# Encoder layer with bidirectional state-space scan, differential attention and gated feed-forward

A Trainium2 kernel in Tile, and a series of changes to it. Each change is traced through the code, then its result is given.

The kernel computes one encoder layer over 512 tokens of width 1024: four groups of a bidirectional state-space scan, eight differential attention heads, an output projection, and a gated feed-forward of 22 blocks, with two layer norms. Weight chunks stream through `wload` into the three-slot tag `raw`, and `wprep` splits each into a float32r high part on ScalarE and a residual on VectorE, so that `mm3` can form three TensorE products per pair. All Python loops are unrolled, and `weave` places matmul units of the next block between the steps of the current one. PSUM results come from `bank`, which hands out tiles of tags such as `mm`, `x`, `ps` and `e`. The framework derives every semaphore from reads and writes of tiles, gives a tile a slot of its tag at its first write, and frees the slot after the tile's last access.

## The inputs

The reference program's inputs, by name, type and shape:

~~~text
x: float32 [1, 512, 1024]
w_in: float32 [1, 1024, 6160]
lambda_q1: float32 [1, 64]
lambda_k1: float32 [1, 64]
lambda_q2: float32 [1, 64]
lambda_k2: float32 [1, 64]
subln_w: float32 [1, 128]
conv_w: float32 [1, 5, 2048]
conv_b: float32 [1, 2048]
dt_bias_fwd: float32 [1, 16]
dt_bias_bwd: float32 [1, 16]
a_log_fwd: float32 [1, 16]
a_log_bwd: float32 [1, 16]
d_skip: float32 [1, 16]
ssm_norm_w: float32 [1, 1024]
w_out: float32 [1, 2048, 1024]
ln1_g: float32 [1, 1024]
ln1_b: float32 [1, 1024]
w_gate: float32 [1, 1024, 2816]
w_up: float32 [1, 1024, 2816]
w_down: float32 [1, 2816, 1024]
ln2_g: float32 [1, 1024]
ln2_b: float32 [1, 1024]
~~~

## The kernel

This version passes the check below.

~~~python
import math
from contextlib import ExitStack, contextmanager
import concourse.bass as bass
import concourse.tile as tile
from concourse import mybir
from concourse._compat import with_exitstack
F32 = mybir.dt.float32
R32 = mybir.dt.float32r
AF = mybir.ActivationFunctionType
ALU = mybir.AluOpType
P = 128
NWARM = 2
S = 512
NT = 4
D = 1024
KT = 8
NG = 4
NH = 16
HEADS = 8
FT = 22
ALPHA = 2.0 ** 0.25
LAMBDA_INIT = 0.8 - 0.6 * math.exp(-0.3 * 0)
EPS = 1e-5
N_IN = 48
I_OUT = N_IN
I_FF = I_OUT + 16
I_DN = I_FF + 2 * FT
N_W = I_DN + FT
OUT_ORDER = [4, 5, 6, 7, 0, 1, 2, 3]
M_LE, M_GE, M_GT, M_LT, M_ONE, M_HM, M_RM, N_M = 0, 128, 256, 384, 512, 640, 656, 660
N_C = 1024
V_BIAS, V_ALOG, V_DSK, V_LAM, N_V = 0, 32, 64, 80, 336
P_CW, P_CB, P_SUB, P_NW, N_P = 0, 80, 96, 97, 105
@with_exitstack
def encoder(ctx, tc, xt, xs, wall, wdt, consts, masks, vecs, pvec, lnv, out):
    nc = tc.nc
    V, A, G, T = nc.vector, nc.scalar, nc.gpsimd, nc.tensor
    PSUM = bass.MemoryType.PSUM
    cp = ctx.enter_context(tc.tile_pool(name="cp", bufs=1))
    wp = ctx.enter_context(tc.tile_pool(name="wp", bufs=3))
    xtp = ctx.enter_context(tc.tile_pool(name="xtp", bufs=1))
    psm = ctx.enter_context(tc.tile_pool(name="psm", bufs=1, space=PSUM))
    banks = {"mm": (psm, 2), "x": (psm, 2)}
    def bank(tag, name):
        pool, n = banks[tag]
        return pool.tile([P, 512], F32, tag=tag, name=name, bufs=n)
    @contextmanager
    def phase_banks(**tags):
        with tc.tile_pool(name="psp", bufs=1, space=PSUM) as pool:
            for t, n in tags.items():
                banks[t] = (pool, n)
            yield
    def weave(steps, units, bare=0):
        n, done = len(steps) - bare, 0
        for i, s in enumerate(steps):
            s()
            upto = min(i + 1, n) * len(units) // n
            for u in units[done:upto]:
                u()
            done = upto
    cst = cp.tile([P, N_C], F32, name="cst")
    vec = cp.tile([P, N_V], F32, name="vec")
    pv = cp.tile([P, N_P], F32, name="pv")
    mhalf = cp.tile([P, 4], F32, name="mhalf")
    lam = cp.tile([P, 2], F32, name="lam")
    nlam = cp.tile([P, 1], F32, name="nlam")
    V.memset(mhalf, -0.5)
    wcache = {}
    AHEAD = 2
    def wload(i):
        raw = wp.tile([P, 1024], F32, tag="raw", name=f"wr{i}")
        nc.sync.dma_start(raw, wall[i])
        return raw
    def wprep(i, raw=None, h=None, l=None):
        raw = wload(i) if raw is None else raw
        if h is None:
            h = wp.tile([P, 1024], R32, tag="wh", name=f"wh{i}")
            l = wp.tile([P, 1024], R32, tag="wl", name=f"wl{i}")
        A.copy(h, raw)
        V.tensor_tensor(l, raw, h.bitcast(F32), op=ALU.subtract)
        wcache[i] = (h, l)
    def wget(i, ahead=None):
        for j in range(i, min(N_W, i + 1 + (AHEAD if ahead is None else ahead))):
            if j not in wcache:
                wprep(j)
        return wcache[i]
    xh = xtp.tile([P, KT, S], R32, tag="xh", name="xh")
    xl = xtp.tile([P, KT, S], R32, tag="xl", name="xl")
    qkv = ExitStack()
    qp_ = [qkv.enter_context(tc.tile_pool(name="qkv", bufs=1))]
    eps_ = ExitStack()
    ep = eps_.enter_context(tc.tile_pool(name="ep", bufs=1))
    msk = ep.tile([P, N_M], F32, name="msk")
    with tc.tile_pool(name="xraw", bufs=1) as xr:
        wd = xr.tile([P, KT, 16], F32, name="wd")
        wdp = xr.tile([P, KT, 32], R32, name="wdp")
        nc.sync.dma_start(wd, wdt)
        raws, wraw = [], []
        for k in range(KT):
            r = xr.tile([P, S], F32, tag=f"r{k}", name=f"xraw{k}")
            nc.sync.dma_start(r, xt[k])
            raws.append(r)
            if k == 1:
                wraw.append(wload(0))
        nc.sync.dma_start(cst[:, 896:1024], consts[:, 896:1024])
        wraw.append(wload(1))
        nc.sync.dma_start(pv, pvec)
        nc.sync.dma_start(msk, masks)
        wraw.append(wload(2))
        nc.sync.dma_start(cst[:, 0:896], consts[:, 0:896])
        nc.gpsimd.dma_start(vec, vecs[None, :].broadcast_to([P, N_V]))
        A.copy(wdp[:, :, 0:16], wd)
        V.tensor_tensor(wdp[:, :, 16:32], wd, wdp[:, :, 0:16].bitcast(F32), op=ALU.subtract)
        dps = bank("x", "dps")
        warm = xr.tile([P, S], F32, name="warm")
        G.memset(warm, 0.0)
        for i in range(NWARM):
            T.matmul(dps[0:32], warm[:, 0:32], warm, start=i == 0, stop=False)
        for k in range(KT):
            A.copy(xh[:, k], raws[k])
            (G if k in (3, 6) else V).tensor_tensor(xl[:, k], raws[k], xh[:, k].bitcast(F32), op=ALU.subtract)
            if k == 1:
                wprep(0, wraw[0])
        wprep(1, wraw[1])
        for k in range(KT):
            T.matmul(dps[0:32], wdp[:, k], xh[:, k], start=False, stop=False)
            T.matmul(dps[0:32], wdp[:, k], xl[:, k], start=False, stop=k == KT - 1)
        dts = ep.tile([32, S], F32, name="dts")
        A.copy(dts, dps[0:32])
        wprep(2, wraw[2])
    dist = cst[:, 0:896]
    ident = cst[:, 896:1024]
    mLE = msk[:, M_LE:M_LE + 128]
    mGE = msk[:, M_GE:M_GE + 128]
    mGT = msk[:, M_GT:M_GT + 128]
    mLT = msk[:, M_LT:M_LT + 128]
    ones = msk[:, M_ONE:M_ONE + 128]
    hmask = msk[:, M_HM:M_HM + 16]
    rk0, rk1 = msk[:, M_RM:M_RM + 1], msk[:, M_RM + 1:M_RM + 2]
    rm0, rm1 = msk[:, M_RM + 2:M_RM + 3], msk[:, M_RM + 3:M_RM + 4]
    V.tensor_scalar(pv[:, 0:P_SUB], pv[:, 0:P_SUB], 0.5, None, op0=ALU.mult)
    def mm3(o, pairs, first=True, last=True):
        n = len(pairs)
        for i, (ah, al, bh, bl) in enumerate(pairs):
            T.matmul(o, ah, bh, start=first and i == 0, stop=False)
            T.matmul(o, ah, bl, start=False, stop=False)
            T.matmul(o, al, bh, start=False, stop=last and i == n - 1)
    def col_units(i, name, done, step=2):
        st = {}
        def unit(k0):
            if k0 == 0:
                st["o"] = bank("mm", name)
                st["w"] = [w.rearrange("p (k c) -> p k c", k=KT) for w in wget(i)]
            h, l = st["w"]
            mm3(st["o"], [(h[:, k], l[:, k], xh[:, k], xl[:, k]) for k in range(k0, k0 + step)],
                first=k0 == 0, last=k0 + step == KT)
            if k0 + step == KT:
                done(st["o"])
        return [lambda k0=k0: unit(k0) for k0 in range(0, KT, step)]
    def row_units(i, name, tag, done):
        st = {}
        def unit(tp, tt, kh):
            if (tp, tt, kh) == (0, 0, 0):
                w0, w1 = wget(i, 2), wget(i + 1, 1)
                st["w"] = [[w.rearrange("p (k c) -> p k c", k=4) for w in ww] for ww in (w0, w1)]
            if (tt, kh) == (0, 0):
                st["o"] = bank(tag, f"{name}{tp}")
            t = 2 * tp + tt
            sl = slice(t * P, (t + 1) * P)
            h, l = st["w"][kh]
            mm3(st["o"][:, tt * 256:(tt + 1) * 256],
                [(xh[:, 4 * kh + k, sl], xl[:, 4 * kh + k, sl], h[:, k], l[:, k]) for k in range(4)],
                first=kh == 0, last=kh == 1)
            if (tt, kh) == (1, 1):
                done(tp, st["o"])
        return [lambda a=(tp, tt, kh): unit(*a) for tp in range(2) for tt in range(2) for kh in range(2)]
    sps = ExitStack()
    def conv_units(g, sp, co):
        def conv_done(c, key, tag):
            def done(o):
                w = pv[:, P_CW + 5 * c:P_CW + 5 * c + 5]
                a = sp.tile([P, S], F32, tag="cacc", name=f"ca_{key}{g}")
                A.activation(a, o, AF.Identity, scale=w[:, 2:3], bias=pv[:, P_CB + c:P_CB + c + 1])
                r = sp.tile([P, S], F32, tag="c" + key, name=f"co_{key}{g}")
                for k in (0, 1, 3, 4):
                    s = k - 2
                    lo, hi = max(0, -s), min(S, S - s)
                    V.scalar_tensor_tensor(a[:, lo:hi], o[:, lo + s:hi + s], w[:, k:k + 1], a[:, lo:hi],
                                           op0=ALU.mult, op1=ALU.add)
                A.activation(r, a, AF.Tanh)
                V.scalar_tensor_tensor(r, r, 1.0, a, op0=ALU.add, op1=ALU.mult)
                co[key, g] = r
            return done
        i0 = 6 * g
        u = col_units(i0, f"pB{g}", conv_done(8 + g, "B", "B"))
        for j in range(2):
            u += col_units(i0 + 1 + j, f"px{g}{j}", conv_done(2 * g + j, f"x{j}", "x"))
        u += col_units(i0 + 3, f"pC{g}", conv_done(12 + g, "C", "C"))
        return u
    sp = sps.enter_context(tc.tile_pool(name="sp", bufs=2))
    co = {}
    first_units = conv_units(0, sp, co)
    dtv = ep.tile([P, 2, NT, NH], F32, name="dtv")
    ex = ep.tile([P, 384], F32, name="ex")
    dd = ep.tile([P, 2, 64], F32, name="dd")
    lhsE = ep.tile([P, S], R32, name="lhsE")
    vals = ep.tile([P, S], F32, name="vals")
    idr = ep.tile([P, P], R32, name="idr")
    off = ep.tile([P, 2, P], R32, name="off")
    def decay_steps(dp):
        fl = lambda t: t.rearrange("p d t h -> p (d t h)")
        small = lambda n: dp.tile([P, 128], F32, name=n)
        y = dp.tile([P, 2, NT, NH], F32, name="y")
        yf = fl(y)
        na, e, u, lu, ru = (small(n) for n in ("na", "e", "u", "lu", "ru"))
        expa = dp.tile([P, 32], F32, name="expa")
        ld = dp.tile([P, 2, NT, NH], F32, name="ld")
        dA = dp.tile([P, 2, NT, NH], F32, name="dA")
        W1 = dp.tile([P, NT, 2, 2, 2, NH], F32, name="W1")
        W2 = dp.tile([P, NT, 2, 2, 2, NH], F32, name="W2")
        T1 = dp.tile([P, S], F32, name="T1")
        def s0():
            dtt = bank("x", "dtt")
            for t in range(NT):
                T.transpose(dtt[:, t * 32:(t + 1) * 32], dts[:, t * P:(t + 1) * P], ident[:32, :32])
            bias = vec[:, V_BIAS:V_BIAS + 32].rearrange("p (d h) -> p d h", d=2)
            dt3 = dtt[:, 0:128].rearrange("p (t q h) -> p t q h", q=2, h=NH)
            dt2 = dp.tile([P, NT, NH], F32, name="dt2")
            V.tensor_copy(dt2, dt3[:, :, 1])
            V.tensor_tensor(dt2, dt3[:, :, 0], dt2, op=ALU.add)
            for d in range(2):
                V.tensor_tensor(y[:, d], dt2, bias[:, d, None, :].broadcast_to([P, NT, NH]), op=ALU.add)
            V.scalar_tensor_tensor(na, yf, -1.0, yf, op0=ALU.mult, op1=ALU.min)
            A.activation(e, na, AF.Exp)
            A.activation(expa, vec[:, V_ALOG:V_ALOG + 32], AF.Exp)
            V.tensor_scalar(u, e, 1.0, None, op0=ALU.add)
            A.activation(lu, u, AF.Ln)
            V.tensor_scalar(na, u, -1.0, None, op0=ALU.add)
            V.tensor_tensor(e, e, na, op=ALU.subtract)
            V.reciprocal(ru, u)
            V.tensor_tensor(e, e, ru, op=ALU.mult)
            V.scalar_tensor_tensor(lu, yf, 0.0, lu, op0=ALU.max, op1=ALU.add)
            V.tensor_tensor(fl(dtv), lu, e, op=ALU.add)
            V.tensor_scalar(u, fl(dtv), math.exp(-20.0), None, op0=ALU.max)
            A.activation(lu, u, AF.Ln)
            V.tensor_scalar(na, yf, 20.0, 0.0, op0=ALU.add, op1=ALU.min)
            V.tensor_tensor(fl(ld), lu, na, op=ALU.add)
            ea3 = expa.rearrange("p (d h) -> p d h", d=2)
            for d in range(2):
                V.scalar_tensor_tensor(dA[:, d], dtv[:, d], -1.0,
                                       ea3[:, d, None, :].broadcast_to([P, NT, NH]),
                                       op0=ALU.mult, op1=ALU.mult)
            G.memset(W2.rearrange("p a b c d e -> p (a b c d e)"), 0.0)
            for d in range(2):
                src = dA[:, d, :, None, :].broadcast_to([P, NT, 2, NH])
                V.tensor_scalar(W1[:, :, d, 0], src, 1.0, None, op0=ALU.mult)
                V.tensor_scalar(W1[:, :, d, 1], src, -1.0, None, op0=ALU.mult)
                V.tensor_scalar(W2[:, :, d, 1], ld[:, d, :, None, :].broadcast_to([P, NT, 2, NH]),
                                1.0, None, op0=ALU.mult)
            V.tensor_copy(idr, ident)
            for d, m in ((0, mGT), (1, mLT)):
                V.tensor_scalar(off[:, d], m, -(2.0 ** 100), None, op0=ALU.mult)
        def s1():
            cum = bank("ps", "cum")
            dAf = dA.rearrange("p d t h -> p d (t h)")
            for j, (m, d) in enumerate(((mLE, 0), (mGT, 0), (mGE, 1), (mLT, 1))):
                T.matmul(cum[:, j * 64:(j + 1) * 64], m, dAf[:, d], start=True, stop=True)
            T.matmul(cum[:, 256:384], ones, fl(dA), start=True, stop=True)
            A.activation(ex, cum[:, 0:384], AF.Exp)
            exd = ex[:, 0:256].rearrange("p (d k c) -> p d k c", d=2, k=2)
            V.tensor_tensor(dd, exd[:, :, 1], dtv.rearrange("p d t h -> p d (t h)"), op=ALU.mult)
            pe = bank("ps", "pe")
            w1 = W1.rearrange("p t d k q h -> p t d (k q h)")
            w2 = W2.rearrange("p t d k q h -> p t d (k q h)")
            for t in range(NT):
                for d in range(2):
                    o = pe[64 * d:64 * d + 64, t * P:(t + 1) * P]
                    T.matmul(o, w1[:, t, d], mLE if d == 0 else mGE, start=True, stop=False)
                    T.matmul(o, w2[:, t, d], ident, start=False, stop=True)
            Hh = dp.tile([P, S], R32, name="Hh")
            Lo = dp.tile([P, S], R32, name="Lo")
            A.copy(Hh, pe)
            V.tensor_tensor(Lo, pe, Hh.bitcast(F32), op=ALU.subtract)
            V.tensor_scalar(T1, Hh.bitcast(F32), rm0, None, op0=ALU.mult)
            V.scalar_tensor_tensor(T1, Lo.bitcast(F32), rm1, T1, op0=ALU.mult, op1=ALU.add)
            V.tensor_scalar(lhsE, T1, rk1, rk0, op0=ALU.mult, op1=ALU.add)
            V.tensor_scalar(vals, T1, rk0, rk1, op0=ALU.mult, op1=ALU.add)
        def s2():
            lsc = T1[:, 0:64]
            for j in range(2):
                a0 = vec[:, V_LAM + 128 * j:V_LAM + 128 * j + 64]
                a1 = vec[:, V_LAM + 128 * j + 64:V_LAM + 128 * j + 128]
                V.tensor_tensor_reduce(out=lsc, in0=a0, in1=a1, scale=1.0, scalar=0.0,
                                       op0=ALU.mult, op1=ALU.add, accum_out=lam[:, j:j + 1])
            A.activation(lam, lam, AF.Exp)
            V.tensor_tensor(nlam, lam[:, 1:2], lam[:, 0:1], op=ALU.subtract)
            V.tensor_scalar(nlam, nlam, -LAMBDA_INIT, None, op0=ALU.add)
        return s0, s1, s2
    ssd_banks = phase_banks(e=2, ps=2)
    ssd_banks.__enter__()
    u = first_units
    with tc.tile_pool(name="dtp", bufs=1, side="right") as dp:
        s0, s1, s2 = decay_steps(dp)
        s0()
        for f in u[:8]:
            f()
        s1()
        for f in u[8:]:
            f()
        s2()
    ea = ex[:, 0:256].rearrange("p (d k t h) -> p d k t h", d=2, k=2, t=NT)
    et = ex[:, 256:384].rearrange("p (d t h) -> p d t h", d=2, t=NT)
    mxs = ExitStack()
    mxp = [mxs.enter_context(tc.tile_pool(name="mxs", bufs=1, side="right"))]
    mixh, mixl = [None] * 16, [None] * 16
    def put_mix(j, src, w):
        h = mixh[j] = mxp[0].tile([P, S], R32, tag=f"mh{j}", name=f"mixh{j}")
        l = mixl[j] = mxp[0].tile([P, S], R32, tag=f"ml{j}", name=f"mixl{j}")
        A.activation(h, src, AF.Copy, scale=w)
        V.scalar_tensor_tensor(l, src, w, h.bitcast(F32), op0=ALU.mult, op1=ALU.subtract)
    bc = lambda a, n: a[:, :, None].broadcast_to([P, 4, n])
    h4 = lambda a: a.rearrange("p (h c) -> p h c", h=4)
    TO = (1, 2, 0, 3)
    def scan_steps(g):
        cT, bT, x0, x1 = (co[k, g] for k in ("C", "B", "x0", "x1"))
        sx, H, Ms, yb, gg = {}, {}, {}, {}, {}
        szs = {}
        ssq = sp.tile([P, NT], F32, tag="ssq", name=f"ssq{g}")
        gs = slice(4 * g, 4 * g + 4)
        sls = [slice(t * P, (t + 1) * P) for t in range(NT)]
        def zdone(tp, o):
            sz = sp.tile([P, S], F32, tag="sz", name=f"sz{g}{tp}", bufs=3)
            A.activation(sz, o, AF.Tanh, scale=0.5)
            V.scalar_tensor_tensor(sz, sz, 1.0, o, op0=ALU.add, op1=ALU.mult)
            szs[tp] = sz
        def tr(t):
            b = bank("ps", f"tr{g}{t}")
            for j, src in enumerate((bT, x0, x1)):
                T.transpose(b[:, j * P:(j + 1) * P], src[:, sls[t]], ident)
            r = sx[t] = sp.tile([P, 384], F32, tag="sx", name=f"sx{g}{t}", bufs=5)
            A.copy(r, b[:, 0:384])
        def state(t):
            b = bank("ps", f"st{g}{t}")
            for d in range(2):
                if t == (3, 0)[d]:
                    continue
                xd = sp.tile([P, 256], F32, tag="xd", name=f"xd{g}{t}{d}", bufs=3)
                V.tensor_tensor(h4(xd), h4(sx[t][:, 128:384]),
                                bc(dd[:, d, t * NH + 4 * g:t * NH + 4 * g + 4], 64), op=ALU.mult)
                T.matmul(b[:, d * 256:(d + 1) * 256], sx[t][:, 0:128], xd, start=True, stop=True)
            if t in (0, 3):
                d = 0 if t == 0 else 1
                h = H[d, (1, 2)[d]] = sp.tile([P, 256], F32, tag="hst", name=f"h{g}{t}", bufs=7)
                A.copy(h, b[:, d * 256:(d + 1) * 256])
                return None
            r = sp.tile([P, S], F32, tag="sst", name=f"sst{g}{t}")
            A.copy(r, b)
            return r
        def recur(d, t, src):
            n = t + 1 if d == 0 else t - 1
            h = H[d, n] = sp.tile([P, 256], F32, tag="hst", name=f"h{g}{t}{d}", bufs=7)
            G.tensor_tensor(h4(h), h4(H[d, t]), bc(et[:, d, t, gs], 64), op=ALU.mult)
            G.tensor_tensor(h, h, src[:, d * 256:(d + 1) * 256], op=ALU.add)
        def states():
            state(0)
            state(3)
        def states2():
            s1, s2 = state(1), state(2)
            recur(0, 1, s1)
            recur(1, 2, s2)
            recur(0, 2, s2)
            recur(1, 1, s1)
        def decay(t):
            rE = sp.tile([P, 4, P], R32, tag="rE", name=f"rE{g}{t}")
            G.tensor_tensor(rE, vals[:, None, sls[t]].broadcast_to([P, 4, P]), bc(hmask[:, gs], P), op=ALU.mult)
            Ls = []
            for d in range(2):
                b = bank("e", f"e{g}{t}{d}")
                T.matmul(b, idr, off[:, d, None, :].broadcast_to([P, 4, P]), start=True, stop=False)
                T.matmul(b, lhsE[64 * d:64 * d + 64, sls[t]],
                         rE[64 * d:64 * d + 64].rearrange("p h l -> p (h l)"), start=False, stop=True)
                L = sp.tile([P, 4, P], F32, tag=f"L{d}", name=f"L{g}{t}{d}", bufs=3 - d)
                A.activation(L.rearrange("p h l -> p (h l)"), b, AF.Exp)
                Ls.append(L)
            yb[t] = b = bank("ps", f"yd{g}{t}")
            T.matmul(b[:, 256:384], bT[:, sls[t]], cT[:, sls[t]], start=True, stop=True)
            V.tensor_tensor(Ls[0], Ls[0], Ls[1], op=ALU.add)
            V.tensor_tensor(Ls[0], Ls[0], b[:, None, 256:384].broadcast_to([P, 4, P]), op=ALU.mult)
            Ms[t] = Ls[0]
        def outp(t):
            b, M = yb[t], Ms[t]
            xs_ = sx[t][:, 128:384]
            for h in range(4):
                T.matmul(b[:, h * 64:(h + 1) * 64], M[:, h], xs_[:, 64 * h:64 * h + 64], start=True, stop=True)
            yo = bank("x", f"yo{g}{t}")
            yy = sp.tile([P, 256], F32, tag="yy", name=f"yy{g}{t}")
            G.tensor_tensor(h4(yy), h4(xs_), bc(vec[:, V_DSK + 4 * g:V_DSK + 4 * g + 4], 64), op=ALU.mult)
            V.tensor_tensor(yy, yy, b[:, 0:256], op=ALU.add)
            ds = [d for d in range(2) if (d, t) in H]
            for d in ds:
                T.matmul(yo[:, d * 256:(d + 1) * 256], cT[:, sls[t]], H[d, t], start=True, stop=True)
            tmp = sp.tile([P, 2, 4, 64], F32, tag="yt", name=f"yt{g}{t}", bufs=1)
            d0, d1 = ds[0], ds[-1] + 1
            V.tensor_tensor(tmp[:, d0:d1], yo[:, d0 * 256:d1 * 256].rearrange("p (d h c) -> p d h c", h=4, c=64),
                            ea[:, d0:d1, 0, t, gs][:, :, :, None].broadcast_to([P, d1 - d0, 4, 64]), op=ALU.mult)
            for d in ds:
                G.tensor_tensor(yy, yy, tmp[:, d].rearrange("p h c -> p (h c)"), op=ALU.add)
            r = gg[t] = sp.tile([P, 256], F32, tag="gg", name=f"gg{g}{t}", bufs=5)
            G.tensor_tensor(r, yy, szs[t // 2][:, (t % 2) * 256:(t % 2) * 256 + 256], op=ALU.mult)
            A.activation(yy, r, AF.Square, accum_out=ssq[:, t:t + 1])
        def tail():
            V.tensor_scalar(ssq, ssq, 1.0 / 1024.0, EPS, op0=ALU.mult, op1=ALU.add)
            G.tensor_tensor(ssq, ssq, mhalf[:, 0:4], op=ALU.pow)
            V.tensor_scalar(ssq, ssq, 0.5, None, op0=ALU.mult)
            for t in range(NT):
                V.tensor_scalar(gg[t], gg[t], ssq[:, t:t + 1], None, op0=ALU.mult)
        def tail2():
            for j in range(2):
                b = bank("ps", f"gt{g}{j}")
                for t in range(NT):
                    T.transpose(b[:, sls[t]], gg[t][:, j * P:(j + 1) * P], ident)
                put_mix(8 + 2 * g + j, b, pv[:, P_NW + 2 * g + j:P_NW + 2 * g + j + 1])
        z = row_units(6 * g + 4, f"z{g}", "x", zdone)
        steps = [lambda: (tr(0), tr(3)), lambda: (decay(TO[0]), tr(1)), lambda: (tr(2), states()), states2]
        for i, t in enumerate(TO):
            if i < 3:
                steps.append(lambda t=TO[i + 1]: decay(t))
            steps.append(lambda t=t: outp(t))
        return z, steps, tail, tail2
    va, qk = {}, {}
    def v_units(hp):
        def done(tp, o):
            if tp == 0:
                va[hp] = qp_[hp % 2].tile([P, NT, 256], F32, tag="va", name=f"va{hp}")
            A.copy(va[hp][:, 2 * tp:2 * tp + 2].rearrange("p t c -> p (t c)"), o)
        return row_units(24 + 6 * hp, f"v{hp}", "mm", done)
    lo64, hi64 = slice(0, 64), slice(64, 128)
    def qk_units(h):
        i = 24 + 6 * (h // 2) + 2 + 2 * (h % 2)
        QS = qp_[h % 2].tile([P, 2, S], R32, tag="QS", name=f"QS{h}")
        KS = qp_[h % 2].tile([P, 2, S], R32, tag="KS", name=f"KS{h}")
        kl = qp_[h % 2].tile([P, S], R32, tag="kl", name=f"kl{h}")
        qk[h] = (QS, KS, kl)
        def qdone(o):
            for a, b, c in ((lo64, hi64, 0), (hi64, lo64, 1)):
                A.activation(QS[a, c], o[a], AF.Copy, scale=-0.125)
                V.scalar_tensor_tensor(QS[b, c], o[a], -0.125, QS[a, c].bitcast(F32),
                                       op0=ALU.mult, op1=ALU.subtract)
        def kdone(o):
            sides = ((lo64, hi64, 0), (hi64, lo64, 1))
            for a, b, c in sides:
                A.copy(KS[a, c], o[a])
                A.copy(KS[b, c], o[a])
            for a, b, c in sides:
                V.tensor_tensor(kl[a], o[a], KS[a, c].bitcast(F32), op=ALU.subtract)
        return col_units(i, f"q{h}", qdone) + col_units(i + 1, f"k{h}", kdone)
    late = []
    for g in range(NG):
        z, steps, tail, tail2 = scan_steps(g)
        for f in z[:6]:
            f()
        for f in late:
            f()
        for f in z[6:]:
            f()
        fill = conv_units(g + 1, sp, co) if g < NG - 1 else v_units(0) + qk_units(0)
        rest = 0 if g < NG - 1 else 6
        weave(steps, fill[:len(fill) - rest])
        tail()
        late = fill[len(fill) - rest:] + [tail2]
    for f in late:
        f()
    ssd_banks.__exit__(None, None, None)
    sps.close()
    eps_.close()
    mxp[0] = mxs.enter_context(tc.tile_pool(name="mxa", bufs=1, side="right"))
    def head_steps(h, ap):
        QS, KS, kl = qk[h]
        vv, j = va[h // 2], h % 2
        tab = ap.tile([P, 896], F32, tag="tab", name=f"tab{h}")
        mn = ap.tile([P, NT, 2], F32, tag="mn", name=f"mn{h}")
        Z = ap.tile([P, NT, 2], F32, tag="Z", name=f"Z{h}")
        rz = ap.tile([P, NT, 2], F32, tag="rz", name=f"rz{h}")
        co_ = ap.tile([P, NT], F32, tag="co", name=f"co{h}")
        oq = ap.tile([P, NT], F32, tag="oq", name=f"oq{h}")
        ss, ats, st = {}, {}, {}
        G.tensor_scalar(tab, dist, 2.0 ** (-(h + 1)), 0.0, op0=ALU.mult, op1=ALU.add)
        def scores(t):
            sl = slice(t * P, (t + 1) * P)
            for c in range(2):
                sb = bank("s", f"s{h}{t}{c}")
                r = (lo64, hi64)[c]
                T.matmul(sb, QS[:, c, sl], KS[:, c], start=True, stop=False)
                T.matmul(sb, QS[r, c, sl], kl[r], start=False, stop=True)
                s = ss[t, c] = ap.tile([P, S], F32, tag="s", name=f"ss{h}{t}{c}", bufs=9)
                V.tensor_tensor_reduce(out=s, in0=sb, in1=tab[:, 384 - 128 * t:896 - 128 * t],
                                       scale=1.0, scalar=3.0e38, op0=ALU.add, op1=ALU.min,
                                       accum_out=mn[:, t, c:c + 1])
                A.activation(s, s, AF.Exp, scale=-1.0, bias=mn[:, t, c:c + 1], accum_out=Z[:, t, c:c + 1])
            V.reciprocal(rz[:, t], Z[:, t])
            V.scalar_tensor_tensor(co_[:, t:t + 1], Z[:, t, 0:1], nlam, rz[:, t, 1:2], op0=ALU.mult, op1=ALU.mult)
            V.scalar_tensor_tensor(ss[t, 0], ss[t, 1], co_[:, t:t + 1], ss[t, 0], op0=ALU.mult, op1=ALU.add)
        def trans(t):
            tb = bank("at", f"at{h}{t}")
            for kt in range(NT):
                T.transpose(tb[:, kt * P:(kt + 1) * P], ss[t, 0][:, kt * P:(kt + 1) * P], ident)
            at = ats[t] = ap.tile([P, S], F32, tag="at", name=f"as{h}{t}")
            if t % 2:
                V.tensor_copy(at, tb)
            else:
                A.copy(at, tb)
        def av(t):
            if t == 0:
                st["o"] = bank("o", f"o{h}")
            o = st["o"][:, t * P:(t + 1) * P]
            for kt in range(NT):
                T.matmul(o, ats[t][:, kt * P:(kt + 1) * P], vv[:, kt, j * P:(j + 1) * P],
                         start=kt == 0, stop=kt == NT - 1)
            sq = ap.tile([P, P], F32, tag="osq", name=f"osq{h}{t}")
            A.activation(sq, o, AF.Square, accum_out=oq[:, t:t + 1])
        def fin():
            f = ap.tile([P, NT], F32, tag="f", name=f"f{h}")
            V.tensor_tensor(f, rz[:, :, 0], rz[:, :, 0], op=ALU.mult)
            V.tensor_tensor(f, f, oq, op=ALU.mult)
            V.tensor_scalar(f, f, 1.0 / 128.0, EPS, op0=ALU.mult, op1=ALU.add)
            G.tensor_tensor(f, f, mhalf[:, 0:4], op=ALU.pow)
            V.scalar_tensor_tensor(f, f, 1.0 - LAMBDA_INIT, rz[:, :, 0], op0=ALU.mult, op1=ALU.mult)
            on = st["on"] = ap.tile([P, NT, P], F32, tag="on", name=f"on{h}", bufs=1)
            V.tensor_tensor(on, st["o"].rearrange("p (t v) -> p t v", t=NT),
                            f[:, :, None].broadcast_to([P, NT, P]), op=ALU.mult)
        def fin2():
            ot = bank("x" if h < HEADS - 2 else "o", f"ot{h}")
            for t in range(NT):
                T.transpose(ot[:, t * P:(t + 1) * P], st["on"][:, t], ident)
            put_mix(h, ot, pv[:, P_SUB:P_SUB + 1])
        both = lambda a, b: lambda: (a(), b())
        s_, t_, a_ = ([lambda t=t, f=f: f(t) for t in range(NT)] for f in (scores, trans, av))
        steps = [s_[0], s_[1], s_[2], t_[0], s_[3], both(t_[1], a_[0]), both(t_[2], a_[1]),
                 both(t_[3], a_[2]), both(a_[3], fin)]
        return steps, fin2
    def pair(i, ahead=None):
        return [w.rearrange("p (k c) -> p k c", k=2) for w in wget(i, ahead)]
    def outer_units(i0, order, lh, ll, acc, n0, n1, total):
        st = {}
        def unit(c, i):
            if i == 0:
                st["w"] = pair(i0 + c)
            h, l = st["w"]
            e = 2 * order[c] + i
            for t in range(NT):
                sl = slice(t * P, (t + 1) * P)
                for b, o, w in acc(t):
                    mm3(b, [(lh[e][:, sl], ll[e][:, sl], h[:, i, o:o + w], l[:, i, o:o + w])],
                        first=c == 0 and i == 0, last=c == total - 1 and i == 1)
        return [lambda c=c, i=i: unit(c, i) for c in range(n0, n1) for i in range(2)]
    acc0 = {}
    def wo0(t):
        if t not in acc0:
            acc0[t] = [(bank("mm" if t < 2 else "x", f"wo0{t}"), 0, 512)]
        return acc0[t]
    with tc.tile_pool(name="qkv1", bufs=1) as q1, tc.tile_pool(name="ap", bufs=2) as ap, phase_banks(s=2, at=1, o=1):
        qp_.append(q1)
        late = None
        vu = None
        BARE = (0, 0, 0, 0, 0, 0, 0, 0)
        for h in range(HEADS):
            if h < 7:
                fill = qk_units(h + 1)
                if h % 2 == 0 and h < 6:
                    vu = v_units(h // 2 + 1)
                    fill = fill + vu[:4]
                elif h % 2:
                    fill = vu[4:] + fill
            else:
                fill = outer_units(I_OUT, OUT_ORDER, mixh, mixl, wo0, 0, 4, 8)
            steps, fin2 = head_steps(h, ap)
            if late is not None:
                steps.insert(3, late)
            weave(steps, fill, BARE[h])
            late = fin2
        for f in outer_units(I_OUT, OUT_ORDER, mixh, mixl, wo0, 4, 7, 8):
            f()
        late()
    qkv.close()
    fx = ctx.enter_context(tc.tile_pool(name="fx", bufs=1))
    xr = fx.tile([P, NT, D], F32, tag="res", name="xr")
    lng = fx.tile([P, D], F32, tag="lng", name="ln1g")
    lnb = fx.tile([P, D], F32, tag="lnb", name="ln1b")
    nc.gpsimd.dma_start(lng, lnv[0][None, :].broadcast_to([P, D]))
    nc.gpsimd.dma_start(lnb, lnv[1][None, :].broadcast_to([P, D]))
    for t in range(NT):
        nc.sync.dma_start(xr[:, t], xs[t])
    st6 = fx.tile([P, NT, 4, 6], F32, name="st6")
    rs = fx.tile([P, NT, 1], F32, name="rs")
    mv = fx.tile([P, NT, 2], F32, name="mv")
    def add_res(t, c0, c1, src):
        V.scalar_tensor_tensor(xr[:, t, c0:c1], xr[:, t, c0:c1], ALPHA, src, op0=ALU.mult, op1=ALU.add)
        for q in range(c0 // 256, c1 // 256):
            V.bn_stats(st6[:, t, q], xr[:, t, q * 256:(q + 1) * 256])
    def norm(t, g, b, done):
        V.bn_aggr(mv[:, t], st6[:, t])
        V.tensor_scalar(rs[:, t], mv[:, t, 1:2], EPS, None, op0=ALU.add)
        G.tensor_tensor(rs[:, t], rs[:, t], mhalf[:, 0:1], op=ALU.pow)
        V.scalar_tensor_tensor(xr[:, t], xr[:, t], mv[:, t, 0:1], g, op0=ALU.subtract, op1=ALU.mult)
        for n in range(2):
            c = slice(n * 512, (n + 1) * 512)
            V.scalar_tensor_tensor(xr[:, t, c], xr[:, t, c], rs[:, t], b[:, c],
                                   op0=ALU.mult, op1=ALU.add)
            if done is not None:
                done(t, n)
    x1h = xtp.tile([P, KT, S], R32, tag="xh", name="x1h")
    x1l = xtp.tile([P, KT, S], R32, tag="xl", name="x1l")
    def x1t(t, n):
        tb = bank("x", f"xt{t}{n}")
        for k in range(4):
            T.transpose(tb[:, k * P:(k + 1) * P], xr[:, t, (4 * n + k) * P:(4 * n + k + 1) * P], ident)
        t3 = tb.rearrange("p (k s) -> p k s", k=4)
        hh = x1h[:, 4 * n:4 * n + 4, t * P:(t + 1) * P]
        ll = x1l[:, 4 * n:4 * n + 4, t * P:(t + 1) * P]
        A.copy(hh, t3)
        V.tensor_tensor(ll, t3, hh.bitcast(F32), op=ALU.subtract)
    def done1(t):
        norm(t, lng, lnb, None)
        if t > 0:
            x1t(t - 1, 0)
            x1t(t - 1, 1)
    ctx.enter_context(phase_banks(ps=4))
    for f in outer_units(I_OUT, OUT_ORDER, mixh, mixl, wo0, 7, 8, 8):
        f()
    for t in range(NT):
        add_res(t, 0, 512, acc0[t][0][0])
    NHELD = 4
    def tile_major(i0, order, lh, ll, acc, done, hold, after):
        n = len(order)
        n0 = n - NHELD
        units = outer_units(i0, order, lh, ll, acc, 0, n0, n)
        for c in range(n0):
            j = c - (n0 - NHELD)
            if j >= 0:
                wprep(i0 + n0 + j, None, *hold(j))
            for f in units[2 * c:2 * c + 2]:
                f()
        after()
        for t in range(NT):
            sl = slice(t * P, (t + 1) * P)
            for b, o, w in acc(t):
                for c in range(n0, n):
                    h, l = pair(i0 + c, ahead=0)
                    for i in range(2):
                        e = 2 * order[c] + i
                        mm3(b, [(lh[e][:, sl], ll[e][:, sl], h[:, i, o:o + w], l[:, i, o:o + w])],
                            first=False, last=c == n - 1 and i == 1)
                add_res(t, 512 + o, 512 + o + w, b)
            done(t)
    acc1 = [[(bank("ps", f"wo1{t}"), 0, 512)] for t in range(NT)]
    with tc.tile_pool(name="hw", bufs=1) as hw:
        tile_major(I_OUT + 8, OUT_ORDER, mixh, mixl, acc1.__getitem__, done1,
                   lambda j: [hw.tile([P, 1024], R32, tag=f"{q}{j}", name=f"hold{q}{j}") for q in "hl"],
                   lambda: wget(I_FF))
    mxs.close()
    ln2g = fx.tile([P, D], F32, tag="lng", name="ln2g")
    ln2b = fx.tile([P, D], F32, tag="lnb", name="ln2b")
    nc.gpsimd.dma_start(ln2g, lnv[2][None, :].broadcast_to([P, D]))
    nc.gpsimd.dma_start(ln2b, lnv[3][None, :].broadcast_to([P, D]))
    hp_ = ctx.enter_context(tc.tile_pool(name="hid", bufs=1, side="right"))
    ft = ctx.enter_context(tc.tile_pool(name="ft", bufs=2))
    hidh, hidl = [None] * FT, [None] * FT
    def ff_mm(f, w, o, c, ahead=None):
        h, l = wget(I_FF + 2 * f + w, ahead)
        h = h.rearrange("p (k c) -> p k c", k=KT)
        l = l.rearrange("p (k c) -> p k c", k=KT)
        mm3(o[:, c], [(h[:, k], l[:, k], x1h[:, k, c], x1l[:, k, c]) for k in range(KT)])
    def ff_act(f, gp, up):
        sg = ft.tile([P, S], F32, tag="sg", name=f"sg{f}", bufs=2)
        A.activation(sg, gp, AF.Silu)
        V.tensor_tensor(sg, sg, up, op=ALU.mult)
        hidh[f] = hp_.tile([P, S], R32, tag=f"hh{f}", name=f"hidh{f}")
        hidl[f] = hp_.tile([P, S], R32, tag=f"hl{f}", name=f"hidl{f}")
        A.copy(hidh[f], sg)
        V.tensor_tensor(hidl[f], sg, hidh[f].bitcast(F32), op=ALU.subtract)
    pre = [[bank("mm" if w == 0 else "ps", f"ff{f}{w}") for w in range(2)] for f in range(2)]
    for c in (slice(0, 256), slice(256, 512)):
        for f in range(2):
            for w in range(2):
                ff_mm(f, w, pre[f][w], c, 0)
                if f == 0 and w == 1 and c.start == 0:
                    x1t(3, 0)
                    x1t(3, 1)
    for f in range(2):
        ff_act(f, *pre[f])
    for f in range(2, FT):
        gp, up = bank("mm", f"ff{f}0"), bank("ps", f"ff{f}1")
        ff_mm(f, 0, gp, slice(0, 512))
        ff_mm(f, 1, up, slice(0, 512))
        ff_act(f, gp, up)
    def store(t, n):
        c = slice(n * 512, (n + 1) * 512)
        nc.sync.dma_start(out[t][:, c], xr[:, t, c])
    def done3(t):
        norm(t, ln2g, ln2b, store)
    order = list(range(11))
    acc2 = [[(bank("ps", f"dn0{t}"), 0, 512)] for t in range(NT)]
    for f in outer_units(I_DN, order, hidh, hidl, acc2.__getitem__, 0, 11, 11):
        f()
    for t in range(NT):
        add_res(t, 0, 512, acc2[t][0][0])
    acc3 = [[(bank("mm" if t < 2 else "x", f"dn1{t}"), 0, 512)] for t in range(NT - 1)]
    acc3.append([(bank(q, f"dn13{q}")[:, 0:256], o, 256) for q, o in (("x", 0), ("ps", 256))])
    keep = [xtp.tile([P, NHELD, 1024], R32, tag=t, name=n) for t, n in (("xh", "keeph"), ("xl", "keepl"))]
    tile_major(I_DN + 11, order, hidh, hidl, acc3.__getitem__, done3,
               lambda j: [q[:, j] for q in keep], lambda: None)
def kernel(**inputs):
    import numpy as np
    import concourse.bacc as bacc
    from concourse.bass_utils import run_bass_kernel_spmd as run
    a = {k: np.ascontiguousarray(v) for k, v in inputs.items()}
    f32 = np.float32
    def kc(w, k, c):
        return w.reshape(k, P, c).transpose(1, 0, 2).reshape(P, k * c)
    w_in, w_out = a["w_in"][0], a["w_out"][0]
    chunks = []
    col = lambda o: kc(w_in[:, o:o + P], KT, P)
    def wide(o):
        return [kc(w_in[512 * i:512 * (i + 1), o:o + 256], 4, 256) for i in range(2)]
    for g in range(NG):
        chunks += [col(5120 + g * P), col(4096 + 256 * g), col(4096 + 256 * g + P), col(5632 + g * P)]
        chunks += wide(3072 + 256 * g)
    for hp in range(4):
        chunks += wide(2048 + 256 * hp)
        for h in (2 * hp, 2 * hp + 1):
            chunks += [col(h * P), col(1024 + h * P)]
    for n in range(2):
        for j in OUT_ORDER:
            chunks.append(kc(w_out[256 * j:256 * (j + 1), 512 * n:512 * (n + 1)], 2, 512))
    wg, wu, wdn = a["w_gate"][0], a["w_up"][0], a["w_down"][0]
    for f in range(FT):
        chunks += [kc(wg[:, f * P:(f + 1) * P], KT, P), kc(wu[:, f * P:(f + 1) * P], KT, P)]
    for n in range(2):
        for j in range(11):
            chunks.append(kc(wdn[256 * j:256 * (j + 1), 512 * n:512 * (n + 1)], 2, 512))
    wall = np.stack(chunks)
    i = np.arange(P)
    row, colm = i[:, None], i[None, :]
    dist = np.abs(row + 384 - np.arange(896)[None, :])
    consts = np.concatenate([dist, row == colm], axis=1).astype(f32)
    kind, part = (row // 32) % 2, (row // 16) % 2
    masks = np.concatenate([row <= colm, row >= colm, row > colm, row < colm, np.ones((P, P)),
                            row % 16 == np.arange(16)[None, :],
                            kind == 0, kind == 1, part == 0, part == 1], axis=1).astype(f32)
    cat = lambda *n: np.concatenate([a[k][0] for k in n])
    vecs = cat("dt_bias_fwd", "dt_bias_bwd", "a_log_fwd", "a_log_bwd", "d_skip",
               "lambda_q1", "lambda_k1", "lambda_q2", "lambda_k2")
    pvec = np.concatenate([
        a["conv_w"][0].reshape(5, 16, P).transpose(2, 1, 0).reshape(P, 80),
        a["conv_b"][0].reshape(16, P).T,
        a["subln_w"][0][:, None],
        a["ssm_norm_w"][0].reshape(8, P).T], axis=1)
    lnv = np.stack([a[k][0] for k in ("ln1_g", "ln1_b", "ln2_g", "ln2_b")])
    x = a["x"][0]
    arrays = {
        "xt": np.ascontiguousarray(x.T).reshape(KT, P, S),
        "xs": x.reshape(NT, P, D),
        "wall": wall,
        "wdt": np.ascontiguousarray(w_in[:, 6144:].reshape(KT, P, 16).transpose(1, 0, 2)),
        "consts": consts,
        "masks": masks,
        "vecs": vecs,
        "pvec": np.ascontiguousarray(pvec),
        "lnv": lnv,
    }
    nc = bacc.Bacc("TRN2", target_bir_lowering=False, num_devices=1)
    args = [nc.dram_tensor("in_" + k, v.shape, mybir.dt.from_np(v.dtype), kind="ExternalInput").ap()
            for k, v in arrays.items()]
    o = nc.dram_tensor("out_y", (NT, P, D), F32, kind="ExternalOutput").ap()
    with tile.TileContext(nc) as tc:
        encoder(tc, *args, o)
    r = run(nc, [{"in_" + k: v for k, v in arrays.items()}], core_ids=[0])
    return r.results[0]["out_y"].reshape(1, S, D)
~~~

## The check

Each version is built for the chip and then run in the instruction-level simulator with its race detector on. The run must end, and the outputs must be finite and agree with the reference within bounds. A version can fail by a data race (a PSUM bank conflict among them), a semaphore race, a deadlock, NaN or inf, wrong values, a read of memory that it has not written, or a refusal by the build. The simulator fills memory that was never written with NaN and refuses most reads of bytes that still belong to an earlier tile. Tile gives a tile its slot at its first write; tiles of one tag take their slots in the order in which the code first writes them, while other ready work may be reordered; a deadlock over slots is found when the kernel is built.

## Change 1, to the kernel above

~~~diff
--- before.py
+++ after.py
@@ -9,7 +9,6 @@
 AF = mybir.ActivationFunctionType
 ALU = mybir.AluOpType
 P = 128
-NWARM = 2
 S = 512
 NT = 4
 D = 1024
@@ -102,32 +101,24 @@
             raws.append(r)
             if k == 1:
                 wraw.append(wload(0))
-        nc.sync.dma_start(cst[:, 896:1024], consts[:, 896:1024])
-        wraw.append(wload(1))
+        nc.sync.dma_start(msk, masks)
         nc.sync.dma_start(pv, pvec)
-        nc.sync.dma_start(msk, masks)
-        wraw.append(wload(2))
-        nc.sync.dma_start(cst[:, 0:896], consts[:, 0:896])
+        nc.sync.dma_start(cst, consts)
         nc.gpsimd.dma_start(vec, vecs[None, :].broadcast_to([P, N_V]))
         A.copy(wdp[:, :, 0:16], wd)
         V.tensor_tensor(wdp[:, :, 16:32], wd, wdp[:, :, 0:16].bitcast(F32), op=ALU.subtract)
         dps = bank("x", "dps")
-        warm = xr.tile([P, S], F32, name="warm")
-        G.memset(warm, 0.0)
-        for i in range(NWARM):
-            T.matmul(dps[0:32], warm[:, 0:32], warm, start=i == 0, stop=False)
         for k in range(KT):
             A.copy(xh[:, k], raws[k])
-            (G if k in (3, 6) else V).tensor_tensor(xl[:, k], raws[k], xh[:, k].bitcast(F32), op=ALU.subtract)
+            (G if k in (3, 5, 7) else V).scalar_tensor_tensor(xl[:, k], raws[k], 1.0, xh[:, k].bitcast(F32),
+                                                     op0=ALU.mult, op1=ALU.subtract)
             if k == 1:
                 wprep(0, wraw[0])
-        wprep(1, wraw[1])
         for k in range(KT):
-            T.matmul(dps[0:32], wdp[:, k], xh[:, k], start=False, stop=False)
+            T.matmul(dps[0:32], wdp[:, k], xh[:, k], start=k == 0, stop=False)
             T.matmul(dps[0:32], wdp[:, k], xl[:, k], start=False, stop=k == KT - 1)
         dts = ep.tile([32, S], F32, name="dts")
         A.copy(dts, dps[0:32])
-        wprep(2, wraw[2])
     dist = cst[:, 0:896]
     ident = cst[:, 896:1024]
     mLE = msk[:, M_LE:M_LE + 128]
@@ -182,6 +173,9 @@
                 a = sp.tile([P, S], F32, tag="cacc", name=f"ca_{key}{g}")
                 A.activation(a, o, AF.Identity, scale=w[:, 2:3], bias=pv[:, P_CB + c:P_CB + c + 1])
                 r = sp.tile([P, S], F32, tag="c" + key, name=f"co_{key}{g}")
+                share = key in ("B", "x0")
+                if share:
+                    A.copy(r, o)
                 for k in (0, 1, 3, 4):
                     s = k - 2
                     lo, hi = max(0, -s), min(S, S - s)
~~~

The change drops the warm-up matmuls and the early loads and splits of weights 1 and 2, reorders the input loads, turns the `xl` residuals into `scalar_tensor_tensor`, three of them on GpSimd, and copies `o` into `r` for `B` and `x0`. Two things are to be checked: whether GpSimd can take `scalar_tensor_tensor` with these operands, and whether `dps` still opens its accumulation group with exactly one `start` matmul.

The residual loop chooses its engine with `(G if k in (3, 5, 7) else V)`. For k = 0, 1 and 2 the call goes to VectorE. At k = 3 it becomes a GpSimd `scalar_tensor_tensor` on `xl[:, 3]`, `raws[3]`, the constant 1.0 and `xh[:, 3]`. All three tensors lie in SBUF, and the arithmetic, `raws` times one minus `xh`, is the wanted residual. The operation itself is the obstacle: `scalar_tensor_tensor` is an instruction of the Vector engine alone, and no choice of operands makes it legal on GpSimd. The build refuses the program at this line, with k = 5 and 7 carrying the same fault behind it.

`dps` receives 16 matmuls, two per k. `start=k == 0` is true only for the `xh` matmul of k = 0, which the code issues first; the other 15 accumulate, and `stop` is set only on the last. That group is opened exactly once. The new `A.copy(r, o)` is harmless too, since `Tanh` rewrites all of `r`. The program still cannot be built.

Verdict: the build refuses it.

Result: the version was refused by the build.

~~~text
ValueError: I-125: Engine Pool is invalid for TensorScalarPtr instruction. Must be DVE. A scalar_tensor_tensor runs only on the Vector engine (DVE), and the compiler refuses the program. Use nc.vector.scalar_tensor_tensor
  line 770, in kernel: encoder(tc, *args, o)
  line 113, in encoder: (G if k in (3, 5, 7) else V).scalar_tensor_tensor(xl[:, k], raws[k], 1.0, xh[:, k].bitcast(F32),
~~~

## Change 2, to the kernel above

~~~diff
--- before.py
+++ after.py
@@ -118,7 +118,8 @@
             T.matmul(dps[0:32], warm[:, 0:32], warm, start=i == 0, stop=False)
         for k in range(KT):
             A.copy(xh[:, k], raws[k])
-            (G if k in (3, 6) else V).tensor_tensor(xl[:, k], raws[k], xh[:, k].bitcast(F32), op=ALU.subtract)
+            (G if k in (3, 5, 7) else V).scalar_tensor_tensor(xl[:, k], raws[k], 1.0, xh[:, k].bitcast(F32),
+                                                     op0=ALU.mult, op1=ALU.subtract)
             if k == 1:
                 wprep(0, wraw[0])
         wprep(1, wraw[1])
@@ -182,11 +183,15 @@
                 a = sp.tile([P, S], F32, tag="cacc", name=f"ca_{key}{g}")
                 A.activation(a, o, AF.Identity, scale=w[:, 2:3], bias=pv[:, P_CB + c:P_CB + c + 1])
                 r = sp.tile([P, S], F32, tag="c" + key, name=f"co_{key}{g}")
+                share = key in ("B", "x0")
+                if share:
+                    A.copy(r, o)
                 for k in (0, 1, 3, 4):
                     s = k - 2
                     lo, hi = max(0, -s), min(S, S - s)
-                    V.scalar_tensor_tensor(a[:, lo:hi], o[:, lo + s:hi + s], w[:, k:k + 1], a[:, lo:hi],
-                                           op0=ALU.mult, op1=ALU.add)
+                    eng, src = (G, r) if share and k > 2 else (V, o)
+                    eng.scalar_tensor_tensor(a[:, lo:hi], src[:, lo + s:hi + s], w[:, k:k + 1], a[:, lo:hi],
+                                             op0=ALU.mult, op1=ALU.add)
                 A.activation(r, a, AF.Tanh)
                 V.scalar_tensor_tensor(r, r, 1.0, a, op0=ALU.add, op1=ALU.mult)
                 co[key, g] = r
@@ -601,7 +606,10 @@
         V.bn_aggr(mv[:, t], st6[:, t])
         V.tensor_scalar(rs[:, t], mv[:, t, 1:2], EPS, None, op0=ALU.add)
         G.tensor_tensor(rs[:, t], rs[:, t], mhalf[:, 0:1], op=ALU.pow)
-        V.scalar_tensor_tensor(xr[:, t], xr[:, t], mv[:, t, 0:1], g, op0=ALU.subtract, op1=ALU.mult)
+        cs = (slice(0, 640), slice(640, 1024))
+        for c, eng in zip(cs, (V, G)):
+            eng.scalar_tensor_tensor(xr[:, t, c], xr[:, t, c], mv[:, t, 0:1], g[:, c],
+                                     op0=ALU.subtract, op1=ALU.mult)
         for n in range(2):
             c = slice(n * 512, (n + 1) * 512)
             V.scalar_tensor_tensor(xr[:, t, c], xr[:, t, c], rs[:, t], b[:, c],
~~~

The change gives GpSimd three `xl` residuals, the last two conv taps of `B` and `x0` read from a copy of `o` in `r`, and columns 640 to 1023 of the subtract-and-scale step in `norm`. Two things are to be checked: whether `r` holds the copy of `o` until both GpSimd taps have read it, and whether GpSimd can execute `scalar_tensor_tensor` as written at all three places.

`A.copy(r, o)` fills all 512 columns of `r` for `B` and `x0`. The GpSimd taps are k = 3, reading `r[:, 1:512]`, and k = 4, reading `r[:, 2:512]`, and both update `a`. The next write of `r` is `A.activation(r, a, AF.Tanh)`. It reads the `a` that the taps write and overwrites the bytes that they read, so two tracked dependencies place it after both taps. The copy lasts long enough.

GpSimd is given `scalar_tensor_tensor` at three places: the residuals for k = 3, 5 and 7, the two taps, and columns 640 to 1023 in `norm` through `zip(cs, (V, G))`. Every operand is in SBUF at all three. The instruction, however, exists only on the Vector engine, so none of the three is legal.

The residual loop stands in the `xraw` block, ahead of any conv unit or call of `norm`. Its iterations 0 to 2 go to VectorE, and k = 3 is the first call on GpSimd. The build refuses the program at that line, and the taps and `norm` repeat the fault later.

Verdict: the build refuses it.

Result: the version was refused by the build.

~~~text
ValueError: I-134: Engine Pool is invalid for TensorScalarPtr instruction. Must be DVE. A scalar_tensor_tensor runs only on the Vector engine (DVE), and the compiler refuses the program. Use nc.vector.scalar_tensor_tensor
  line 784, in kernel: encoder(tc, *args, o)
  line 121, in encoder: (G if k in (3, 5, 7) else V).scalar_tensor_tensor(xl[:, k], raws[k], 1.0, xh[:, k].bitcast(F32),
~~~

## Change 3, to the kernel above

~~~diff
--- before.py
+++ after.py
@@ -127,7 +127,6 @@
             T.matmul(dps[0:32], wdp[:, k], xl[:, k], start=False, stop=k == KT - 1)
         dts = ep.tile([32, S], F32, name="dts")
         A.copy(dts, dps[0:32])
-        wprep(2, wraw[2])
     dist = cst[:, 0:896]
     ident = cst[:, 896:1024]
     mLE = msk[:, M_LE:M_LE + 128]
~~~

The change removes `wprep(2, wraw[2])`, so the tile that `wload(2)` filled early has no reader and weight 2 is loaded again when `wget` first reaches it. Two things are to be checked: whether the unread `raw` tile gives its slot back to later loads of that tag, and whether `wcache[2]` is filled from a completed load before any matmul uses it.

`wp` has `bufs=3`, so tag `raw` has three slots. `wload(0)`, `wload(1)` and `wload(2)` fill them in the `xraw` block. The first conv unit calls `wget(0)`, whose range is j = 0, 1, 2; 0 and 1 are in `wcache`, and j = 2 runs `wprep(2)` with `raw=None`, a fourth load. It needs one of the three slots back. Those of weights 0 and 1 are freed once the `A.copy` and `V.tensor_tensor` of their `wprep` have read them. The unread tile's slot is freed too: a release waits for all accesses of a tile, and here the only one is the filling DMA. That DMA depends on no later instruction, so the slot comes back.

`wprep(2)` writes `wh` from `raw` and then `wl` from both, and stores the pair in `wcache[2]` before `wget` returns. `A.copy` follows the completed second load through its read of `raw`, and each matmul follows the split whose tile, `h` or `l`, it reads. The high and low tiles are still first written in the order 0, 1, 2, 3.

Verdict: it passes the check.

Result: the version passed the check.

## Change 4, to the kernel above

This one passes the check and is taken as given; a later change starts from it.

~~~diff
--- before.py
+++ after.py
@@ -10,6 +10,7 @@
 ALU = mybir.AluOpType
 P = 128
 NWARM = 2
+SHARE = {}
 S = 512
 NT = 4
 D = 1024
@@ -182,11 +183,16 @@
                 a = sp.tile([P, S], F32, tag="cacc", name=f"ca_{key}{g}")
                 A.activation(a, o, AF.Identity, scale=w[:, 2:3], bias=pv[:, P_CB + c:P_CB + c + 1])
                 r = sp.tile([P, S], F32, tag="c" + key, name=f"co_{key}{g}")
+                share = SHARE.get(key, ())
                 for k in (0, 1, 3, 4):
                     s = k - 2
                     lo, hi = max(0, -s), min(S, S - s)
-                    V.scalar_tensor_tensor(a[:, lo:hi], o[:, lo + s:hi + s], w[:, k:k + 1], a[:, lo:hi],
-                                           op0=ALU.mult, op1=ALU.add)
+                    if k in share:
+                        A.activation(r, o, AF.Copy, scale=w[:, k:k + 1])
+                        G.tensor_tensor(a[:, lo:hi], a[:, lo:hi], r[:, lo + s:hi + s], op=ALU.add)
+                    else:
+                        V.scalar_tensor_tensor(a[:, lo:hi], o[:, lo + s:hi + s], w[:, k:k + 1], a[:, lo:hi],
+                                               op0=ALU.mult, op1=ALU.add)
                 A.activation(r, a, AF.Tanh)
                 V.scalar_tensor_tensor(r, r, 1.0, a, op0=ALU.add, op1=ALU.mult)
                 co[key, g] = r
~~~

## Change 5, on top of change 4

~~~diff
--- before.py
+++ after.py
@@ -10,7 +10,7 @@
 ALU = mybir.AluOpType
 P = 128
 NWARM = 2
-SHARE = {}
+SHARE = {"B": (4,), "x0": (4,)}
 S = 512
 NT = 4
 D = 1024
~~~

The change fills `SHARE` so that tap 4 of `B` and `x0` becomes a ScalarE scaled copy of `o` into `r` and a GpSimd add into `a`. Two things are to be checked: whether `r` keeps the scaled tap until the GpSimd add has read it, before `Tanh` overwrites it, and whether the earlier first write of `r` can always obtain a slot of its tag.

For k = 4 the offset is s = 2, so lo = 0 and hi = 510. ScalarE writes `w[:, 4:5]` times `o` into all 512 columns of `r`, and GpSimd adds `r[:, 2:512]` into `a[:, 0:510]`. `A.activation(r, a, AF.Tanh)` reads the `a` that the add writes and overwrites the `r` that it reads, so it follows the add. GpSimd touches only SBUF. The copy reads the bank of `o` beside the VectorE taps, a pairing that the Trainium skill's page "PSUM — Partial Sum Buffer" calls a collision, and the framework serializes accesses to one bank of a tile.

`sp` has `bufs=2`, so `cB` and `cx0` have two slots each, and each group writes one tile per tag. Groups 0 and 1 take fresh slots; groups 2 and 3 reuse theirs. Outside the conv units, the readers of group 0's tiles are `tr` and `decay`, all issued in the `weave` of g = 0, while group 2's units run in the `weave` of g = 1. Those readers wait on nothing from the new block, so the earlier first write obtains its slot.

Verdict: it passes the check.

Result: the version passed the check.

## Change 6, on top of change 5

~~~diff
--- before.py
+++ after.py
@@ -10,7 +10,7 @@
 ALU = mybir.AluOpType
 P = 128
 NWARM = 2
-SHARE = {"B": (4,), "x0": (4,)}
+SHARE = {"B":(4,),"x0":(4,),"x1":(4,)}
 S = 512
 NT = 4
 D = 1024
~~~

The change adds `x1` to `SHARE`, so tap 4 of that block also goes through a scaled copy in `r` and a GpSimd add. Two things are to be checked: whether the `cx1` slot that `r` takes has lost all readers of its earlier tile by the time the copy writes it, and whether the GpSimd add into `a` is ordered between the VectorE taps and `Tanh`.

Tag `cx1` has the two slots of `sp`, and each group writes one tile into it. Outside the conv unit its readers are the transposes in `tr`, one for each t from 0 to 3, issued in the first three of a group's eleven steps. Group 2's tile takes the slot of group 0. The units of group 2 are woven into the scan of group 1, after every step of group 0 has been issued. The slot is released by those four transposes and the conv unit's own accesses of the tile, none of which needs group 2, so the scaled copy can make the first write. Group 3 follows group 1 in the same way.

In `a`, `Identity` writes 512 columns; VectorE taps 0, 1 and 3 then update columns 2 to 511, 1 to 511 and 0 to 510. The GpSimd add reads and writes `a[:, 0:510]`, overlapping all three, so it follows them. `Tanh` reads the whole of `a`, so it follows the add. Columns 510 and 511 get no tap 4, because its sources would lie past column 511.

Verdict: it passes the check.

Result: the version passed the check.
